# A change to a kernel

A Trainium2 kernel in raw Bass. Each change is traced through the code before it is run; then its result is given, and at the end why.

## The inputs

From the reference program:

~~~python
D_MODEL = 2048
BATCH = 1
SEQ = 256
DEPTH = 1
MOBA_HEADS = 8
MOBA_HEAD_DIM = 128
MOBA_WIDTH = MOBA_HEADS * MOBA_HEAD_DIM
MOBA_BLOCK = 256
MOBA_TOPK = 3
MOBA_Q_CHUNK = 64
PARTIAL_ROPE_DIM = MOBA_HEAD_DIM // 4
MLA_HEADS = 8
MLA_NOPE_DIM = 128
MLA_ROPE_DIM = 64
MLA_V_DIM = 128
MLA_Q_RANK = 512
MLA_KV_RANK = 256
MLA_WIDTH = MLA_HEADS * MLA_V_DIM
MLA_Q_BLOCK = 128
ROPE_THETA = 500000.0
D_FF = -(-8 * D_MODEL // (3 * 256)) * 256
EPS = 1e-6
N_BRANCHES = 2
IN_SIZES = (MOBA_WIDTH, MOBA_WIDTH, MOBA_WIDTH, MLA_Q_RANK, MLA_KV_RANK, MLA_ROPE_DIM, N_BRANCHES * D_MODEL)
IN_COLS = sum(IN_SIZES)
GLA_HEADS = 4
GLA_DK = 128
GLA_DV = 256
GLA_RANK = 16
GLA_TAU = 16.0
GLA_CHUNK = 64
DIFF_HEADS = 4
DIFF_DQK = 128
DIFF_DV = 2 * DIFF_DQK
Q_BLOCK = 128
D_FF_2 = 5632
CONV_W = 3
GLA_QK = GLA_HEADS * GLA_DK
GLA_V = GLA_HEADS * GLA_DV
DIFF_QK = DIFF_HEADS * 2 * DIFF_DQK
DIFF_V = DIFF_HEADS * DIFF_DV
MIX_WIDTH = GLA_V + DIFF_V
IN_COLS_2 = sum(IN_SPLITS)
def setup_inputs(seed=0):
    out = dict(first_inputs(seed))
    for name, value in second_inputs(seed + 1).items():
        if name != "x":
            out[name + "_2"] = value
    return out
def setup_inputs(seed=0):
    import zlib
    import numpy as np
    out = dict(_drawn_inputs(seed))
    spreads = {}
    factors = {'attn_norm': 5.311,
     'q_norm': 8.0,
     'kv_norm': 8.0,
     'b_alpha_2': 2.754,
     'lambda_q1_2': 8.0,
     'conv_b_2': 4.983,
     'ffn_norm': 8.0}
    for name, (base, spread) in spreads.items():
        noise = np.random.default_rng([zlib.crc32(name.encode()), seed]).standard_normal(out[name].shape)
        drawn = base * np.exp(spread * noise) if base else spread * noise
        out[name] = __import__('jax').numpy.asarray(drawn.astype(out[name].dtype))
    for name, factor in factors.items():
        out[name] = (out[name] * factor).astype(out[name].dtype)
    return out
~~~

## The kernel

This version passes the check below. Parts that the changes do not touch are left out, as marked.

~~~python
from contextlib import ExitStack
import numpy as np
import concourse.bass as bass
from concourse import mybir
F32 = mybir.dt.float32
F32R = mybir.dt.float32r
I32 = mybir.dt.int32
ALU = mybir.AluOpType
ACT = mybir.ActivationFunctionType
AX = mybir.AxisListType
ds = bass.ds
P = 128
TT = 2
T = P * TT
W = 512
CK = 2
RING = 4
LEAD = 3
# ... lines 19 to 21 left out
D = 2048
KD = D // P
DT = D // W
DFF = 5632
KF = DFF // P
FT = DFF // W
# ... lines 28 to 57 left out
V_ATT, V_Q, V_KV, V_FFN, V_FIN, V_PRE2, V_PRE3, V_BAL, V_GLA, V_DIF, V_ROWS = 0, 16, 20, 22, 38, 54, 70, 86, 90, 92, 94
V_CW, V_CB = 94, 94 + 3 * KF
V_ALL = V_CB + KF
F_S = (0, 3, 5)
D_S = (4, 7, 10, 13, 16, 19)
D_S2 = (5, 9, 13, 16, 19)
# ... lines 64 to 75 stand in the diff
        return self.g0 + self.forms.index(k)
def places(runs):
    slots, prev, turn = [], [], []
    for order, (n, skips) in zip(PLACES, runs):
        at, start = 0, len(slots)
# ... lines 81 to 91 left out
        self.start, self.i, self.per = start, i, per
    def at(self, k):
        if self.per == 0 or (isinstance(self.i, int) and self.i == 0):
            return self.start + k
        return self.i * self.per + (self.start + k)
# ... lines 97 to 101 left out
        self.i, self.i0, self.per = 0, 0, 0
    def loop(self, i, i0, per):
        self.base, self.k = self.base + self.k, 0
        self.i, self.i0, self.per = i, i0, per
    def end(self, turns):
        assert self.k == self.per, f"the body's chain has {self.k} steps, not {self.per}"
        self.base, self.k, self.per = self.base + turns * self.per, 0, 0
# ... lines 109 to 116 left out
    def step(self, ins):
        self.mark(ins)
        self.join()
# ... lines 120 to 125 left out
    turn, rest = divmod(g - first - step, period)
# ... lines 127 to 131 left out
def two_blocks(nc, a, out):
    ctx = ExitStack()
    with ctx:
# ... lines 135 to 139 left out
        def at(name, word, shape, dt=F32):
            return nc.alloc_sbuf_tensor_at(name, [P] + shape, dt, offset=base + 4 * word)
        xa = [at("xa_hi", A0, [KD, T], F32R), at("xa_lo", A0 + 4096, [KD, T], F32R)]
        xb = [at("xb_hi", B0, [KD, T], F32R), at("xb_lo", B0 + 4096, [KD, T], F32R)]
        ff = [at("ff_hi", A0, [KF, T], F32R), at("ff_lo", A0 + KF * T, [KF, T], F32R)]
        ff_raw = at("ff_raw", A0, [KF, T])
        ff_lo = at("ff_in_place_lo", A0, [KF, T], F32R)
        ff_hi = at("ff_top_hi", A0 + KF * T, [KF, T], F32R)
        f0 = A0 + KF * T
# ... lines 149 to 163 left out
        hres = at("hres", H0, [TT, D])
# ... lines 165 to 180 left out
        lo = at("lo", R0 + 8192, [RING, CK, W], F32R)
# ... lines 182 to 188 stand in the diff
        lmask = at("lmask", m, [LEVELS, P])
# ... lines 190 to 239 left out
        ss_h4, ss_h, rs_h = stat(12, 8), stat(20, 2), stat(22, 2)
# ... lines 241 to 251 left out
        acc = [psum(f"acc{j}", [P, TT, W]) for j in range(2)]
# ... lines 253 to 259 left out
        acc_free = [sem(f"acc_free{j}") for j in range(2)]
        staged = sem("staged")
        turned = sem("turned")
        hi_side = sem("hi_side")
        side = sem("side")
# ... lines 265 to 267 left out
        t1_ok, t2_ok, t3_ok, t4_ok = sem("t1_ok"), sem("t2_ok"), sem("t3_ok"), sem("t4_ok")
        t_hi, t_lo, t_used = sem("t_hi"), sem("t_lo"), sem("t_used")
        xf_sum, xf_hi, xf_lo = sem("xf_sum"), sem("xf_hi"), sem("xf_lo")
        p1_out, v_ok, x_ok, u_ok, y_ok = sem("p1_out"), sem("v_ok"), sem("x_ok"), sem("u_ok"), sem("y_ok")
        tile_sum, gate_ok, ff_out = sem("tile_sum"), sem("gate_ok"), sem("ff_out")
# ... lines 273 to 288 left out
        squares = sem("squares")
        var_ok = sem("var_ok")
        root_ok = sem("root_ok")
        rstd_ok = sem("rstd_ok")
# ... lines 293 to 331 left out
        res_in = sem("res_in")
# ... lines 333 to 346 left out
        w_a, w_b, w_out = rows_of(a["w_branch_a"]), rows_of(a["w_branch_b"]), rows_of(a["w_out"])
        w_gate, w_up, w_down = rows_of(a["w_gate"]), rows_of(a["w_up"]), rows_of(a["w_down"])
        w_o2, w_f2, w_fo2 = rows_of(a["w_o_2"]), rows_of(a["w_ffn_in_2"]), rows_of(a["w_ffn_out_2"])
        PH = {}
# ... lines 351 to 357 stand in the diff
        n_item = 0
        for name, tiles, k, items in order:
            PH[name] = (n_chunk, n_tile, n_item, k // CK)
            n_chunk += tiles * k // CK + (name == "ffn2")
            n_tile += tiles if name != "ga" else 0
            n_item += items
        SQ = dict(x=2, c=3, h=7, f=11, x2=13, m0=17, m1=18, x3=20, g0=24, g1=25)
        X_AT = {1: (1,), 2: (2,), 3: (3,), 4: (4, 5), 5: (6, 7)}
        X3_AT = {5: (4, 5), 6: (6, 7)}
# ... lines 367 to 397 stand in the diff
            if p.wide:
                return tf[:, p.set(k) % 2], tf_raw[:, p.set(k) % 2]
            return td[:, :], td_raw[:, :]
        def gains(row, n=4):
            return [vec[:, row + q:row + q + 1] for q in range(n)]
        def stages(item):
            return 2 * (item + 1)
# ... lines 405 to 410 left out
        def _(sp):
# ... lines 412 to 421 left out
            def tile(n, c0, w, col, k, width=W):
                for c in range(k // CK):
                    load(n, c0 + c, w[:, CK * c:CK * c + CK, ds(col, width)])
# ... lines 425 to 440 left out
            def couple(phase, w1, w2, col1, col2, k, n_pairs):
                n0 = PH[phase][0]
                per = 2 * k // CK
                for i in pairs(sp, n_pairs):
                    n = Count(n0, i, per)
                    tile(n, 0, w1, col1 + i * W, k)
                    tile(n, k // CK, w2, col2 + i * W, k)
# ... lines 448 to 453 left out
            for j in range(4):
# ... lines 455 to 462 stand in the diff
                        c = p.chunk(k, h)
                        slot = f_slot[c]
                        if f_prev[c] is not None:
# ... lines 466 to 472 stand in the diff
            for p in run_b:
# ... lines 474 to 509 left out
        def _(pe):
            def turn(item, src, pair, blocks=4, wait=True):
                if wait:
                    pe.wait_ge(staged, stages(item))
                for kb in range(blocks):
                    for t in range(TT):
                        last = nc.tensor.transpose(mis[pair][:, kb, t * P:(t + 1) * P],
                                                   src[:, t, kb * P:(kb + 1) * P], ident[:, :])
                last.then_inc(turned, 1)
# ... lines 519 to 579 left out
            def tiles_of(tile0, i=0, per=0):
                return Count(tile0 - tile0 % 2, i, per)
# ... lines 582 to 767 left out
            for i in pairs(pe, DT):
                n = Count(n0, i, 2 * per)
                if isinstance(i, int):
                    pe.wait_ge(y_done, MH)
                    tile(n, 0, 8, xb, tiles_of(t0), t0 % 2, beside=lambda c: mla_steps(4 * KD // CK + c))
                    pe.wait_ge(y_done, 2 * MH)
                else:
# ... lines 775 to 791 stand in the diff
                return ((acc[p.par][:, 0, :], acc[p.par][:, 1, :]),
                        (acc[1 - p.par][:, 0, :], acc[1 - p.par][:, 1, :]))
# ... lines 794 to 799 left out
            def touch(p, name, begun):
# ... lines 801 to 803 left out
# ... lines 804 to 818 stand in the diff
                        pe.wait_ge(a_in, turned_out)
                if p.no and name == "q7":
                    pe.wait_ge(x_ok, p.no)
                if p.no and name == "q5":
                    pe.wait_ge(y_ok, p.no)
                    if turned_out:
# ... lines 825 to 831 stand in the diff
                    return [[xf[:, F_S.index(k), j, f, :] for j in range(2)] for f in range(4)]
                if p.run:
                    return [[ef4[:, D_S2.index(k), j, f, :] for j in range(2)] for f in range(4)]
                return [operand(p, 2 * k, 1)] + [[ef[:, D_S.index(k), j, f, :] for j in range(2)] for f in range(3)]
            def strassen(p, k, begun):
# ... lines 837 to 843 left out
                t1, t2, t4 = ([tt[:, j, f, :] for j in range(2)] for f in range(3))
# ... lines 845 to 848 left out
                product(bank_p1, a11, *b11, touch(p, "p1", begun), end)
# ... lines 850 to 857 stand in the diff
# ... lines 858 to 881 left out
            def strip(j):
                return hres[:, :, j * W:(j + 1) * W]
# ... lines 884 to 890 stand in the diff
                        pe.wait_ge(ff_out, n_ffn)
                        turn(i3 - 1, stg, 1)
                    if p is d0 and k % 2 == 0:
                        pe.wait_ge(side, i2 + k // 2 + 1)
# ... lines 895 to 1061 left out
        def _(act):
# ... lines 1063 to 1065 left out
            def split(n, c, width=W):
                slot = (n.start + c) % RING
                act.wait_ge(raw_in[slot], landed(n, c))
                if n.low(c) >= RING:
                    act.wait_ge(chunk_used, n.at(c - RING + 1))
                nc.scalar.activation(hi[:, slot, :, 0:width], raw[:, slot, :, 0:width], ACT.Copy)\
                    .then_inc(hi_ready, 1)
            def root(k, dst):
                act.wait_ge(var_ok, k + 1)
                nc.scalar.activation(dst, dst, ACT.Sqrt).then_inc(root_ok, 1)
# ... lines 1076 to 1086 left out
            def results(n, c):
                act.wait_ge(chunk_used, n.at(c + 1))
            def ev(dst, par, scale, width=W):
                nc.scalar.activation(dst, acc[par][:, 0, 0:width], ACT.Copy, scale=scale)\
# ... lines 1091 to 1102 stand in the diff
                for q in range(4):
                    last = nc.scalar.activation(dst[0][:, 4 * j + q, t * P:(t + 1) * P],
                                                half_bank(h)[:, q * P:(q + 1) * P], ACT.Copy,
                                                scale=vec[:, row + 4 * j + q:row + 4 * j + q + 1])
# ... lines 1107 to 1250 left out
            for i in pairs(act, DT):
                n = Count(n0, i, 2 * per)
                first = isinstance(i, int)
                for c in range(2 * per):
# ... lines 1255 to 1257 left out
                    if first:
                        attention_steps(4 * KD // CK + c, MLA_FIRST, MH, ab, head_out, False)
# ... lines 1260 to 1296 stand in the diff
                if f_prev[c] is None:
                    act.wait_ge(chunk_used, old_use(p, c))
                if k in p.forms and h == 1:
                    act.wait_ge(t3_ok, p.set(k) + 1)
                nc.scalar.activation(wf[:, f_slot[c], 0, :, :], wf_raw[:, f_slot[c], 1, :, :], ACT.Copy)\
                    .then_inc(f_hi, 1)
            def t_hi_of(p, k):
                tt, tr = t_set(p, k)
                act.wait_ge(t4_ok, p.set(k) + 1)
# ... lines 1306 to 1311 stand in the diff
            def ff_copy(m):
                act.wait_ge(turned, i2 + m + 1)
# ... lines 1314 to 1317 left out
            def ff_split_hi(m, run=0):
# ... lines 1319 to 1322 left out
                for q, k in enumerate(D_RUNS[run]):
                    if k // 2 == m:
                        dst, src = (ef4, ef4_raw) if run else (ef, ef_raw)
                        nc.scalar.activation(dst[:, q, 0, :, :], src[:, q, 1, :, :], ACT.Copy).then_inc(ef_hi, 1)
            def p1_copy(p):
                act.wait_ge(t_used, p.set(p.forms[-1]) + 1)
                if p.stage == "ffn2":
# ... lines 1330 to 1337 stand in the diff
            def first_chunks(p):
                f_hi_of(p, 0, 0)
                f_hi_of(p, 0, 1)
                f_hi_of(p, 1, 0)
                if 0 in p.forms:
                    t_hi_of(p, 0)
            def strip_squares(j):
                act.wait_ge(staged, stages(i3 + j))
                act.wait_ge(squares, SQ["h"] + j)
                for t in range(TT):
                    last = square(hres[:, t, j * W:(j + 1) * W], stg2[:, t, :], ss_f4[:, 4 * t + j:4 * t + j + 1])
                last.then_inc(squares, 1)
# ... lines 1350 to 1361 stand in the diff
                f_hi_of(p, 4, 0)
                t_hi_of(p, 3)
# ... lines 1364 to 1379 left out
            for p in (d0, d1):
                for k in range(2, p.nk):
                    if k != 2:
# ... lines 1383 to 1389 stand in the diff
                        ff_split_hi(k // 2 + 1)
# ... lines 1391 to 1545 left out
            for c in range(2 * per):
# ... lines 1547 to 1552 left out
                if c == 9:
                    root(10, rs_x3)
                    act.wait_ge(rstd_ok, 11)
                if c == per + LEAD:
                    results(n, per - 1)
                    for t in range(TT):
# ... lines 1559 to 1565 stand in the diff
                act.wait_ge(tile_sum, 4 * (p.no + 1))
                for src, dst in zip(sums_of(p), (stg, stg2)):
                    for t in range(TT):
                        last = nc.scalar.activation(dst[:, t, :], src[:, t, :], ACT.Copy, scale=rs_x3[:, t:t + 1])
                    last.then_inc(staged, 1)
# ... lines 1571 to 1675 left out
        def _(dve):
            chain = Chain(dve, dve_chain)
            V = nc.vector
            def split(n, c, width=W):
                slot = (n.start + c) % RING
                dve.wait_ge(hi_ready, n.at(c + 1))
                V.tensor_tensor(lo[:, slot, :, 0:width], raw[:, slot, :, 0:width],
                                hi[:, slot, :, 0:width].bitcast(F32), ALU.subtract).then_inc(lo_ready, 1)
# ... lines 1684 to 1690 left out
            def norm4(k, ss4, ss, rs, after):
                dve.wait_ge(squares, after)
                chain.step(V.tensor_reduce(ss, ss4.rearrange("p (t j) -> p t j", t=TT), AX.X, ALU.add))
                norm(k, ss, rs, D, 0)
# ... lines 1695 to 1706 left out
            def results(n, c):
                dve.wait_ge(chunk_used, n.at(c + 1))
# ... lines 1709 to 1901 left out
            def mix(tile_b, col):
                par = (t0 + 1) % 2
                gated(par, stg2, col)
                dve.wait_ge(acc_free[par], tile_b.at(2))
                V.tensor_tensor(stg[:, :, :], stg[:, :, :], stg2[:, :, :], ALU.add).then_inc(staged, 2)
            even = t0 - t0 % 2
            odd = (t0 + 1) - (t0 + 1) % 2
            for i in pairs(dve, DT):
                n = Count(n0, i, 2 * per)
                first = isinstance(i, int)
                for c in range(2 * per):
# ... lines 1913 to 1919 left out
                    if c == 7:
                        if first:
                            for par in range(2):
                                dve.wait_ge(acc_free[par], 2 * ((t0 + 1 - par) // 2))
# ... lines 1924 to 1964 stand in the diff
                chain.mark(V.tensor_tensor(out[FD], a21, a11, ALU.subtract))
# ... lines 1966 to 1987 stand in the diff
# ... lines 1988 to 2004 left out
            def f_lo_of(p, k, h):
                c = p.chunk(k, h)
                dve.wait_ge(f_hi, c + 1)
                V.tensor_tensor(wf[:, f_slot[c], 1, :, :], wf_raw[:, f_slot[c], 1, :, :],
                                wf[:, f_slot[c], 0, :, :].bitcast(F32), ALU.subtract).then_inc(f_lo, 1)
            def t_lo_of(p, k):
                tt, tr = t_set(p, k)
                dve.wait_ge(t_hi, p.set(k) + 1)
                V.tensor_tensor(tt[:, 1, :, :], tr[:, 1, :, :], tt[:, 0, :, :].bitcast(F32), ALU.subtract)\
                    .then_inc(t_lo, 1)
            def strassen(p, k):
                for _ in sums(p, k):
                    pass
                dve.wait_ge(t4_ok, p.set(k) + 1)
                f_lo_of(p, k, 0)
                f_lo_of(p, k, 1)
                t_lo_of(p, k)
            def middle(p):
                du, us = sums_of(p)
                dve.wait_ge(p1_out, p.no + 1)
                V.tensor_tensor(us[:, 0, :], misf[1][:, W:2 * W], du[:, 0, :], ALU.subtract).then_inc(v_ok, 1)
                dve.wait_ge(v_ok, p.no + 1)
                V.tensor_tensor(du[:, 1, :], misf[0][:, W:2 * W], us[:, 0, :], ALU.add).then_inc(x_ok, 1)
                V.tensor_tensor(us[:, 0, :], misf[1][:, 0:W], us[:, 0, :], ALU.add).then_inc(u_ok, 1)
            def middle_end(p):
                du, us = sums_of(p)
                dve.wait_ge(x_ok, p.no + 1)
                V.tensor_tensor(us[:, 1, :], misf[1][:, 0:W], du[:, 1, :], ALU.add).then_inc(y_ok, 1)
            def finish(p):
                du = sums_of(p)[0]
                out = stg if p is e0 else du
                dve.wait_ge(f_used, p.chunk(p.nk - 1, 0) + 1)
                dve.wait_ge(y_ok, p.no + 1)
                V.tensor_tensor(out[:, 0, :], acc[p.par][:, 0, :], du[:, 0, :], ALU.add).then_inc(tile_sum, 1)
                V.tensor_tensor(out[:, 1, :], acc[p.par][:, 1, :], du[:, 1, :], ALU.subtract).then_inc(tile_sum, 1)
            def finish_up(p):
                us = sums_of(p)[1]
                out = stg2 if p is e0 else us
                dve.wait_ge(f_used, p.chunk(p.nk - 1, 1) + 1)
                for t in range(TT):
                    V.tensor_tensor(out[:, t, :], acc[1 - p.par][:, t, :], us[:, t, :], ALU.add).then_inc(tile_sum, 1)
            def gated_up(p):
                dve.wait_ge(gate_ok, p.no + 1)
                dve.wait_ge(tile_sum, 4 * (p.no + 1))
                for t in range(TT):
                    V.scalar_tensor_tensor(stg[:, t, :], usum[:, t, :], rs_h[:, t:t + 1], dsum[:, t, :],
                                           ALU.mult, ALU.mult).then_inc(staged, 1)
            def new_strip(p, h):
                x, j = sums_of(p)[h], 2 * p.i + h
                dve.wait_ge(tile_sum, 4 * p.no + 2 * h + 2)
                for t in range(TT):
                    V.tensor_tensor(hres[:, t, j * W:(j + 1) * W], hres[:, t, j * W:(j + 1) * W], x[:, t, :], ALU.add)\
                        .then_inc(staged, 1)
# ... lines 2058 to 2071 left out
            def ff_split_lo(m, run=0):
# ... lines 2073 to 2075 left out
                for q, k in enumerate(D_RUNS[run]):
                    if k // 2 == m:
                        dve.wait_ge(ef_hi, len(D_S) * run + q + 1)
                        dst, src = (ef4, ef4_raw) if run else (ef, ef_raw)
                        V.tensor_tensor(dst[:, q, 1, :, :], src[:, q, 1, :, :], dst[:, q, 0, :, :].bitcast(F32),
                                        ALU.subtract).then_inc(ef_lo, 1)
# ... lines 2082 to 2101 stand in the diff
                f_lo_of(p, 4, 1)
                strassen(p, 5)
                for k in (6, 7):
                    f_lo_of(p, k, 0)
                    f_lo_of(p, k, 1)
# ... lines 2107 to 2123 stand in the diff
                    ff_split_lo(1)
# ... lines 2125 to 2130 left out
            for p in (d0, d1):
                for k in range(1, p.nk):
# ... lines 2133 to 2139 stand in the diff
                        strassen(p, k)
# ... lines 2141 to 2389 left out
            for c in range(2 * per):
                for h in X3_AT.get(c, ()):
                    x3_lo(h)
# ... lines 2393 to 2401 stand in the diff
                dve.wait_ge(conv_tap, m + 1)
# ... lines 2403 to 2424 left out
            V.engine_nop().then_inc(staged, 2)
            V.engine_nop().then_inc(raw_in[F_OLD2 % RING], 16)
            V.engine_nop().then_inc(hi_ready, 1)
            V.engine_nop().then_inc(lo_ready, 1)
# ... lines 2429 to 2435 stand in the diff
                if p.i > F_FIRST:
# ... lines 2437 to 2528 left out
        def _(pool):
# ... lines 2530 to 2576 left out
            for j in range(3):
                pool.wait_ge(acc_free[(tu + j) % 2], 2 * ((tu + j) // 2 + 1))
            for t in range(TT):
                rotate(qm[:, t, :].rearrange("p (h f) -> p h f", f=NOPE + ROPE)[:, :, NOPE:], t,
# ... lines 2581 to 2591 stand in the diff
# ... lines 2592 to 2635 left out
~~~

## The check

Each version is built for the chip and then run in the instruction-level simulator with its race detector on. The run must end, and the outputs must be finite and agree with the reference within bounds. A version can fail by a data race, a semaphore race, a deadlock, NaN or inf, wrong values, a read of memory that it has not written, or a refusal by the build. The simulator fills memory that was never written with NaN and refuses most reads of bytes that still belong to an earlier tile.

## Change 1, to the kernel above

~~~diff
--- before.py
+++ after.py
@@ -64,12 +64,15 @@
 D_RUNS = (D_S, D_S2)
 PLACES = ((1, 0, 3, 5, 2, 4), (0, 1, 2, 4, 3, 5))
 F_FIRST = 1
+O_S = (3, 5)
+X_ORDER = (1, 2, 0)
+E_S = (5,)
 FD, FE, FF_, FG = 0, 1, 2, 3
 class Pair:
     def __init__(self, no, run, stage, i, nk, forms, c0, g0, t0):
         self.no, self.run, self.stage, self.i, self.nk, self.forms = no, run, stage, i, nk, forms
         self.c0, self.g0, self.t0, self.par = c0, g0, t0, t0 % 2
-        self.wide = stage in ("ffn", "ffn2")
+        self.wide = stage in ("out", "ffn", "ffn2")
     def chunk(self, k, h):
         return self.c0 + 2 * k + h
     def set(self, k):
@@ -182,7 +185,6 @@
         m = M0
         stg = at("stg", m, [TT, W]); m += 1024
         stg2 = at("stg2", m, [TT, W]); m += 1024
-        res = at("res", m, [TT, W])
         dsum_d = at("dsum_d", m, [TT, W])
         a_sb = at("a_sb", m, [4, T])
         conv = at("conv", m, [4, T]); m += 1024
@@ -351,7 +353,7 @@
         order = [
             ("qkv", 6, KD, 0), ("gate0", 4, KD, 0), ("cq", 1, KD, 1), ("ckv", 1, KD, 1),
             ("uq", 3, 4, 0), ("ukv", 4, 2, 0),
-            ("gate1", 4, KD, 0), ("branch", 8, 8, 4), ("out", 4, KD, 4), ("ffn", 2 * F_FIRST, KD, FT),
+            ("gate1", 4, KD, 0), ("branch", 8, 8, 4), ("out", 0, KD, 4), ("ffn", 0, KD, FT),
             ("down", 0, KF, 4), ("in2a", 2, KD, 0), ("ga", 1, CK, 0), ("in2b", NB, KD, 4),
             ("o2", 4, KD, 0), ("ffn2", 2 * F_FIRST, KD, FT), ("down2", 2, KF, 0)]
         n_chunk = n_tile = 0
@@ -367,31 +369,41 @@
         def half_bank(h):
             return misf[h // 2 % 2][:, h % 2 * W:(h % 2 + 1) * W]
         runs, c, g = [[], []], 0, 0
-        for run, stages_of in enumerate((("ffn", "down"), ("ffn2", "down2"))):
+        for run, stages_of in enumerate((("out", "ffn", "down"), ("ffn2", "down2"))):
             tile0 = PH[stages_of[0]][1]
-            for i in range(F_FIRST, FT):
-                p = Pair(sum(map(len, runs)), run, stages_of[0], i, KD // CK, F_S[1:] if i == F_FIRST else F_S, c, g,
-                         tile0)
-                runs[run].append(p)
-                c, g = c + 2 * p.nk, g + len(p.forms)
-            for i in range((DT // 2, 1)[run]):
-                p = Pair(sum(map(len, runs)), run, stages_of[1], i, KF // CK, D_RUNS[run], c, g, tile0)
-                runs[run].append(p)
-                c, g = c + 2 * p.nk, g + len(p.forms)
+            for stage in stages_of:
+                first = F_FIRST if stage == "ffn2" else 0
+                for i in range(first, dict(out=DT // 2, ffn=FT, ffn2=FT, down=DT // 2, down2=1)[stage]):
+                    nk, forms = KD // CK, F_S
+                    if stage in ("down", "down2"):
+                        nk, forms = KF // CK, D_RUNS[run]
+                    elif i == first:
+                        forms = dict(out=O_S, ffn=E_S, ffn2=F_S[1:])[stage]
+                    p = Pair(sum(map(len, runs)), run, stage, i, nk, forms, c, g, tile0)
+                    runs[run].append(p)
+                    c, g = c + 2 * p.nk, g + len(p.forms)
         run_b, run_c = runs
         n_ffn = FT - F_FIRST
+        out0, out1, f0 = run_b[:3]
+        ffn_b = run_b[3:-2]
         d0, d1, e0 = run_b[-2], run_b[-1], run_c[-1]
         ends = [r[-1].chunk(r[-1].nk - 1, 1) + 1 for r in runs]
         F_END = ends[0]
         skips = [d0.chunk(2, 0), d0.chunk(6, 0), d1.chunk(2, 0), d1.chunk(6, 0)]
         f_slot, f_prev, f_turn = places(((ends[0], skips), (ends[1] - ends[0], ())))
-        F_OLD = PH["ffn"][0] + 2 * F_FIRST * KD // CK
+        F_OLD = PH["out"][0]
         F_OLD2 = PH["ffn2"][0] + 2 * F_FIRST * KD // CK
         def last_in(slot, run=0):
             return max(c for c in range(ends[run]) if f_slot[c] == slot) + 1
         def old_use(p, c):
             start = (F_OLD, F_OLD2)[p.run]
             return max(n for n in range(start - RING, start) if n % RING // 2 == f_slot[c] % 2) + 1
+        def evictions(run, par):
+            n = PH["ffn2"][1] + 2 * F_FIRST if run else PH["out"][1]
+            return 2 * len(range(par, n, 2))
+        def forms_due(stage, q):
+            at = ("out", "ffn", "ffn2").index(stage)
+            return len(F_S) * at + (X_ORDER if stage == "out" else range(len(F_S))).index(q) + 1
         def sums_of(p):
             return (dsum, usum) if p.wide else (dsum_d, usum_d)
         def t_set(p, k):
@@ -455,8 +467,6 @@
                 tile(Count(PH["ukv"][0]), j, w_ukv, j * W, 2)
             plain("gate1", w_in, C_GATE + D, KD, 2)
             couple("branch", w_a, w_b, 0, 0, 8, DT)
-            plain("out", w_out, 0, KD, 2)
-            couple("ffn", w_gate, w_up, 0, 0, KD, F_FIRST)
             def pair_chunks(p):
                 for k in range(p.nk):
                     for h in range(2):
@@ -466,7 +476,7 @@
                             sp.wait_ge(f_used, f_prev[c] + 1)
                         else:
                             sp.wait_ge(lo_ready if slot < 2 else chunk_used, old_use(p, c))
-                        w, col = {"ffn": ((w_gate, w_up)[h], p.i * W), "down": (w_down, (2 * p.i + h) * W),
+                        w, col = {"out": (w_out, (2 * p.i + h) * W), "ffn": ((w_gate, w_up)[h], p.i * W), "down": (w_down, (2 * p.i + h) * W),
                                   "ffn2": (w_f2, h * DFF + p.i * W), "down2": (w_fo2, h * W)}[p.stage]
                         sp.dma_start(wf_raw[:, slot, 1, :, :], w[:, CK * k:CK * k + CK, col:col + W])\
                             .then_inc(f_in[slot], 16)
@@ -775,17 +785,7 @@
                     tile(n, 0, 8, xb, tiles_of(t0, i, 2), t0 % 2)
                 tile(n, per, 8, xb, tiles_of(t0 + 1, i, 2), (t0 + 1) % 2, k0=8,
                      hook=None if isinstance(i, int) else {0: lambda: turn(i + (i0 - 1), stg, 0)})
-            i1 = PH["out"][2]
-            n0, t0, _, per = PH["out"]
-            tile(Count(n0), 0, KD, xa, tiles_of(t0), t0 % 2, sides=i0,
-                 hook={4: lambda: turn(i1 - 1, stg, 0)})
-            for j in range(1, DT):
-                tile(Count(n0), j * per, KD, xa, tiles_of(t0 + j), (t0 + j) % 2,
-                     hook={4: lambda j=j: turn(i1 + j - 1, stg, 0)})
-            i2 = PH["ffn"][2]
-            n0, t0, _, per = PH["ffn"]
-            tile(Count(n0), 0, KD, xb, tiles_of(t0), t0 % 2, sides=i1, hook={4: lambda: turn(i2 - 1, stg, 0)})
-            tile(Count(n0), per, KD, xb, tiles_of(t0 + 1), (t0 + 1) % 2)
+            i1, i2 = PH["out"][2], PH["ffn"][2]
             bank_p1, bank_q7 = misf[0][:, 0:W], misf[0][:, W:2 * W]
             bank_q5, bank_q6 = misf[1][:, 0:W], misf[1][:, W:2 * W]
             def results_of(p):
@@ -804,15 +804,17 @@
                 first = p is runs[p.run][0]
                 if name in ("c11", "c21") and not {"c11", "c21"} & (begun - {name}):
                     if first:
-                        pe.wait_ge(acc_free[p.par], 2 * (p.t0 // 2 + 1))
+                        pe.wait_ge(acc_free[p.par], evictions(p.run, p.par))
                     else:
                         pe.wait_ge(tile_sum, 4 * p.no - 2)
                 if name in ("c12", "c22") and not {"c12", "c22"} & (begun - {name}):
                     if first:
-                        pe.wait_ge(acc_free[1 - p.par], 2 * ((p.t0 + 1) // 2 + 1))
+                        pe.wait_ge(acc_free[1 - p.par], evictions(p.run, 1 - p.par))
                     else:
                         pe.wait_ge(tile_sum, 4 * p.no)
-                turned_out = p.i - F_FIRST if p.wide else FT
+                turned_out = FT if not p.wide else max(p.i - F_FIRST, 0) if p.stage != "out" else 0
+                if name == "p1" and p in (out0, f0):
+                    pe.wait_ge(side, i1 if p is out0 else i2)
                 if p.no and name == "p1":
                     pe.wait_ge(p1_out, p.no)
                     if p.run and turned_out:
@@ -825,7 +827,7 @@
                         pe.wait_ge(b_in if p.run else ff_out, turned_out)
                 return True
             def operand(p, kb, t):
-                x = xb if p.wide else [ff_hi, ff_lo]
+                x = xa if p.stage == "out" else xb if p.wide else [ff_hi, ff_lo]
                 return [x[j][:, kb, t * P:(t + 1) * P] for j in range(2)]
             def forms(p, k):
                 if p.wide:
@@ -850,8 +852,8 @@
                 if not late:
                     product(c11, a12, *b21, False, False).then_inc(f_used, 1)
                 pe.wait_ge(f_lo, cb + 1)
-                if p.wide and p.i <= F_FIRST + 1:
-                    pe.wait_ge(xf_lo, len(F_S) * p.run + F_S.index(k) + 1)
+                if p.wide and p.i <= p.run + 1:
+                    pe.wait_ge(xf_lo, forms_due(p.stage, F_S.index(k)))
                 if p in (d0, e0):
                     pe.wait_ge(ef_lo, len(D_S) * p.run + D_RUNS[p.run].index(k) + 1)
                 product(bank_q7, form[FD], *t3, touch(p, "q7", begun), end)
@@ -884,7 +886,21 @@
             for p in run_b:
                 begun = set()
                 for k in range(p.nk):
-                    if p.stage == "ffn" and k == p.nk - 1:
+                    if p is out0 and k == 1:
+                        pe.wait_ge(side, i1 - 1)
+                        turn(i1 - 1, stg, 0)
+                    if p is out0 and k % 2 == 0:
+                        pe.wait_ge(side, i1 - DT + k // 2 + 1)
+                    if p is out1 and k == p.nk - 1:
+                        pe.wait_ge(y_ok, p.no + 1)
+                        for j in range(2):
+                            turn(i1 + j, strip(j), j)
+                    if p is f0 and k % 2 == 0:
+                        pe.wait_ge(side, i1 + k // 2 + 1)
+                    if p is f0 and k == 2:
+                        for j in range(2):
+                            turn(i1 + 2 + j, strip(2 + j), j)
+                    if p in ffn_b and k == p.nk - 1:
                         pe.wait_ge(y_ok, p.no + 1)
                         turn(i2 + p.i - 1, stg, 1)
                     if p is d0 and k == 2:
@@ -1091,12 +1107,6 @@
                     .then_inc(acc_free[par], 1)
             def square(src, dst, total):
                 return nc.scalar.activation(dst, src, ACT.Square, accum_out=total)
-            def keep(item, ss4, j):
-                act.wait_ge(staged, stages(item) - 1)
-                for t in range(TT):
-                    last = square(stg[:, t, :], stg2[:, t, :], ss4[:, 4 * t + j:4 * t + j + 1])
-                last.then_inc(squares, 1)
-                nc.scalar.activation(hres[:, :, j * W:(j + 1) * W], stg[:, :, :], ACT.Copy).then_inc(staged, 1)
             def half_hi(h, halves, dst, turned_ok, hi_ok, row):
                 t, j = halves[h]
                 act.wait_ge(turned_ok, h + 1)
@@ -1260,37 +1270,18 @@
                     if not first and c == 7:
                         side_hi(i + (i0 - 1), xa, i * 4 - 4)
                     split(n, c)
-            i1 = PH["out"][2]
-            n0, t0, _, per = PH["out"]
-            for j in range(DT):
-                for c in range(per):
-                    if c == LEAD and j > 0:
-                        keep(i1 + j - 1, ss_h4, j - 1)
-                    if c == 7 and j == 0:
-                        side_hi(i1 - 1, xa, 4 * (DT - 1))
-                    if c == 7 and j > 0:
-                        side_hi(i1 + j - 1, xb, 4 * (j - 1), gains(V_FFN + 4 * (j - 1)))
-                    split(Count(n0), j * per + c)
-            n0, t0, i2, per = PH["ffn"]
-            n = Count(n0)
-            def x_form_hi(q, run=0):
-                act.wait_ge(xf_sum, len(F_S) * run + q + 1)
+            i1, i2 = PH["out"][2], PH["ffn"][2]
+            def x_form_hi(stage, q):
+                act.wait_ge(xf_sum, forms_due(stage, q))
                 nc.scalar.activation(xf[:, q, 0, :, :], xf_raw[:, q, 1, :, :], ACT.Copy).then_inc(xf_hi, 1)
-            for c in range(2 * per):
-                if c == LEAD:
-                    keep(i2 - 1, ss_h4, DT - 1)
-                    root(2, rs_h)
-                if c == 7:
-                    side_hi(i2 - 1, xb, 4 * (DT - 1), gains(V_FFN + 12))
-                    act.wait_ge(rstd_ok, 3)
-                if c == per + LEAD:
-                    results(n, per - 1)
-                    for t in range(TT):
-                        nc.scalar.activation(stg2[:, t, :], acc[t0 % 2][:, t, :], ACT.Silu,
-                                             scale=rs_h[:, t:t + 1]).then_inc(acc_free[t0 % 2], 1)
-                if c in (10, 12, 14):
-                    x_form_hi((c - 10) // 2)
-                split(n, c)
+            def h_squares(j):
+                act.wait_ge(staged, stages(i1 + j))
+                act.wait_ge(squares, SQ["c"] + j)
+                for t in range(TT):
+                    last = square(hres[:, t, j * W:(j + 1) * W], stg2[:, t, :], ss_h4[:, 4 * t + j:4 * t + j + 1])
+                last.then_inc(squares, 1)
+            def h_hi(j):
+                side_hi(i1 + j, xb, 4 * j, gains(V_FFN + 4 * j), pair=j % 2)
             def f_hi_of(p, k, h):
                 c = p.chunk(k, h)
                 act.wait_ge(f_in[f_slot[c]], 16 * f_turn[c])
@@ -1306,6 +1297,7 @@
                 nc.scalar.activation(tt[:, 0, :, :], tr[:, 1, :, :], ACT.Copy).then_inc(t_hi, 1)
             def gates_on(p):
                 act.wait_ge(tile_sum, 4 * p.no + 2)
+                act.wait_ge(rstd_ok, 3)
                 for t in range(TT):
                     last = nc.scalar.activation(dsum[:, t, :], dsum[:, t, :], ACT.Silu, scale=rs_h[:, t:t + 1])
                 last.then_inc(gate_ok, 1)
@@ -1330,8 +1322,10 @@
                     act.wait_ge(staged, stages(PH["ffn2"][2] + p.i - 1))
                 elif p is e0:
                     act.wait_ge(ff_out, 2 * FT)
-                elif p.stage == "ffn":
+                elif p in ffn_b:
                     act.wait_ge(staged, stages(i2 + p.i - 1))
+                elif p in (out1, f0):
+                    act.wait_ge(staged, stages(i1 + 2 * p.no - 2))
                 elif p is d1:
                     act.wait_ge(staged, stages(i3 + 1))
                 nc.scalar.activation(sums_of(p)[0][:, 0, :], misf[0][:, 0:W], ACT.Copy).then_inc(p1_out, 1)
@@ -1350,12 +1344,68 @@
             def x2_hi(j, pair):
                 side_hi(i3 + j, xb, 4 * j, [gfin[:, 4 * j + q:4 * j + q + 1] for q in range(4)], pair=pair)
             i3 = PH["down"][2]
-            first_chunks(run_b[0])
-            f_hi_of(run_b[0], 1, 1)
-            f_hi_of(run_b[0], 2, 0)
-            for p in run_b[:n_ffn]:
-                if p.no:
-                    gates_on(run_b[p.no - 1])
+            for k in range(3):
+                f_hi_of(out0, k, 0)
+                f_hi_of(out0, k, 1)
+            side_hi(i1 - 1, xa, 4 * (DT - 1))
+            x_form_hi("out", 1)
+            f_hi_of(out0, 3, 0)
+            f_hi_of(out0, 3, 1)
+            f_hi_of(out0, 4, 0)
+            t_hi_of(out0, 3)
+            x_form_hi("out", 2)
+            f_hi_of(out0, 4, 1)
+            f_hi_of(out0, 5, 0)
+            f_hi_of(out0, 5, 1)
+            f_hi_of(out0, 6, 0)
+            t_hi_of(out0, 5)
+            x_form_hi("out", 0)
+            for k, h in ((6, 1), (7, 0), (7, 1)):
+                f_hi_of(out0, k, h)
+            p1_copy(out0)
+            first_chunks(out1)
+            for k, h in ((1, 1), (2, 0), (2, 1), (3, 0), (3, 1), (4, 0)):
+                f_hi_of(out1, k, h)
+            t_hi_of(out1, 3)
+            f_hi_of(out1, 4, 1)
+            h_squares(0)
+            f_hi_of(out1, 5, 0)
+            f_hi_of(out1, 5, 1)
+            f_hi_of(out1, 6, 0)
+            t_hi_of(out1, 5)
+            h_squares(1)
+            for k, h in ((6, 1), (7, 0), (7, 1)):
+                f_hi_of(out1, k, h)
+            p1_copy(out1)
+            f_hi_of(f0, 0, 0)
+            h_hi(0)
+            f_hi_of(f0, 0, 1)
+            h_hi(1)
+            for k, h in ((1, 0), (1, 1), (2, 0), (2, 1), (3, 0)):
+                f_hi_of(f0, k, h)
+            h_hi(2)
+            f_hi_of(f0, 3, 1)
+            h_hi(3)
+            f_hi_of(f0, 4, 0)
+            x_form_hi("ffn", 0)
+            f_hi_of(f0, 4, 1)
+            x_form_hi("ffn", 1)
+            h_squares(2)
+            x_form_hi("ffn", 2)
+            f_hi_of(f0, 5, 0)
+            f_hi_of(f0, 5, 1)
+            f_hi_of(f0, 6, 0)
+            t_hi_of(f0, 5)
+            h_squares(3)
+            root(2, rs_h)
+            for k, h in ((6, 1), (7, 0), (7, 1)):
+                f_hi_of(f0, k, h)
+            p1_copy(f0)
+            first_chunks(run_b[3])
+            f_hi_of(run_b[3], 1, 1)
+            f_hi_of(run_b[3], 2, 0)
+            for p in ffn_b:
+                gates_on(run_b[p.no - 1])
                 f_hi_of(p, 2, 1)
                 f_hi_of(p, 3, 0)
                 f_hi_of(p, 3, 1)
@@ -1383,7 +1433,7 @@
                         f_hi_of(p, k, 0)
                     f_hi_of(p, k, 1)
                     if p is d0 and k == 2:
-                        gates_on(run_b[n_ffn - 1])
+                        gates_on(ffn_b[-1])
                     if p is d0 and k == 5:
                         ff_copy(FT - 1)
                     if p is d0 and k % 2 == 0 and k // 2 + 1 < FT:
@@ -1559,7 +1609,7 @@
                         nc.scalar.activation(stg[:, t, :], acc[t0 % 2][:, t, :], ACT.Copy,
                                              scale=rs_x3[:, t:t + 1]).then_inc(acc_free[t0 % 2], 1)
                 if c in (11, 13, 15):
-                    x_form_hi((c - 11) // 2, 1)
+                    x_form_hi("ffn2", (c - 11) // 2)
                 if c >= RING:
                     split(n, c)
             def scaled(p):
@@ -1924,41 +1974,14 @@
                         results(n, per - 1)
                         gated(t0 % 2, stg, i * W)
                     split(n, c)
-            def add(item, n, c, par, old):
-                results(n, c)
-                for t in range(TT):
-                    V.tensor_tensor(stg[:, t, :], acc[par][:, t, :], old[:, t, :], ALU.add).then_inc(acc_free[par], 1)
-                V.engine_nop().then_inc(staged, 1)
-            i1 = PH["out"][2]
-            n0, t1, _, per = PH["out"]
-            for j in range(DT):
-                for c in range(per):
-                    if c == LEAD and j == 0:
-                        results(Count(n0), -1)
-                        mix(Count(odd + 2 * (DT - 1)), D + (DT - 1) * W)
-                    if c == LEAD and j > 0:
-                        dve.wait_ge(res_in, 16 * j)
-                        add(i1 + j - 1, Count(n0), j * per - 1, (t1 + j - 1) % 2, res)
-                    if c == 7 and j == 0:
-                        side_lo(i1 - 1, xa, 4 * (DT - 1))
-                    if c == 7 and j > 0:
-                        side_lo(i1 + j - 1, xb, 4 * (j - 1), gains(V_FFN + 4 * (j - 1)))
-                    split(Count(n0), j * per + c)
-            n0, t0, i2, per = PH["ffn"]
-            def swiglu(n, gate_tiles):
-                par = (t0 + 1) % 2
-                dve.wait_ge(acc_free[t0 % 2], gate_tiles)
-                results(n, -1)
-                for t in range(TT):
-                    V.scalar_tensor_tensor(stg[:, t, :], acc[par][:, t, :], rs_h[:, t:t + 1], stg2[:, t, :],
-                                           ALU.mult, ALU.mult).then_inc(acc_free[par], 1)
-                V.engine_nop().then_inc(staged, 2)
-            n = Count(n0)
-            def x_forms(q):
-                k = F_S[q]
+            i1, i2 = PH["out"][2], PH["ffn"][2]
+            def x_forms(stage, q):
+                k, x, n = F_S[q], xa if stage == "out" else xb, forms_due(stage, q)
+                if n > 1:
+                    dve.wait_ge(xf_sum, n - 1)
                 tmp = usum[:, 0, :].rearrange("p (a b) -> p a b", a=2)
-                chain.step(V.tensor_tensor(tmp, xb[0][:, 2 * k:2 * k + 2, :].bitcast(F32),
-                                           xb[1][:, 2 * k:2 * k + 2, :].bitcast(F32), ALU.add))
+                chain.step(V.tensor_tensor(tmp, x[0][:, 2 * k:2 * k + 2, :].bitcast(F32),
+                                           x[1][:, 2 * k:2 * k + 2, :].bitcast(F32), ALU.add))
                 a11, a21 = (tmp[:, 0, t * P:(t + 1) * P] for t in range(2))
                 a12, a22 = (tmp[:, 1, t * P:(t + 1) * P] for t in range(2))
                 out = [xf_raw[:, q, 1, j, :] for j in range(4)]
@@ -1966,22 +1989,10 @@
                 chain.step(V.tensor_tensor(out[FE], a21, a22, ALU.subtract))
                 chain.step(V.tensor_tensor(out[FF_], a22, out[FD], ALU.subtract))
                 V.tensor_tensor(out[FG], a12, out[FF_], ALU.subtract).then_inc(xf_sum, 1)
-            def x_form_lo(q, run=0):
-                dve.wait_ge(xf_hi, len(F_S) * run + q + 1)
+            def x_form_lo(stage, q):
+                dve.wait_ge(xf_hi, forms_due(stage, q))
                 V.tensor_tensor(xf[:, q, 1, :, :], xf_raw[:, q, 1, :, :], xf[:, q, 0, :, :].bitcast(F32), ALU.subtract)\
                     .then_inc(xf_lo, 1)
-            for c in range(2 * per):
-                if c == LEAD:
-                    dve.wait_ge(res_in, 16 * DT)
-                    add(i2 - 1, n, -1, (t0 - 1) % 2, res)
-                    norm4(2, ss_h4, ss_h, rs_h, SQ["h"])
-                if c == 7:
-                    side_lo(i2 - 1, xb, 4 * (DT - 1), gains(V_FFN + 12))
-                if c in (9, 11, 13):
-                    x_forms((c - 9) // 2)
-                if c in (11, 13, 15):
-                    x_form_lo((c - 11) // 2)
-                split(n, c)
             def sums(p, k):
                 ca, cb, g = p.chunk(k, 0), p.chunk(k, 1), p.set(k)
                 sa, sb, tr = f_slot[ca], f_slot[cb], t_set(p, k)[1]
@@ -2082,20 +2093,99 @@
             def x2_lo(j, pair):
                 side_lo(i3 + j, xb, 4 * j, [gfin[:, 4 * j + q:4 * j + q + 1] for q in range(4)], pair=pair)
             i3 = PH["down"][2]
-            f_lo_of(run_b[0], 0, 0)
-            dve.wait_ge(acc_free[t0 % 2], 2 * (t0 // 2 + 1))
+            def h_lo(j):
+                side_lo(i1 + j, xb, 4 * j, gains(V_FFN + 4 * j), pair=j % 2)
+            def to_next(p):
+                after = run_b[p.no + 1]
+                more = sums(after, 0)
+                next(more)
+                middle_end(p)
+                next(more)
+                dve.wait_ge(t4_ok, after.set(0) + 1)
+                f_lo_of(after, 0, 0)
+                f_lo_of(after, 0, 1)
+                f_lo_of(after, 1, 0)
+                t_lo_of(after, 0)
+                finish(p)
+                finish_up(p)
+            f_lo_of(out0, 0, 0)
+            f_lo_of(out0, 0, 1)
             results(Count(F_OLD), -1)
-            for t in range(TT):
-                V.scalar_tensor_tensor(stg[:, t, :], acc[(t0 + 1) % 2][:, t, :], rs_h[:, t:t + 1], stg2[:, t, :],
-                                       ALU.mult, ALU.mult).then_inc(acc_free[(t0 + 1) % 2], 1)
-            V.engine_nop().then_inc(staged, 2)
-            f_lo_of(run_b[0], 0, 1)
-            f_lo_of(run_b[0], 1, 0)
-            for p in run_b[:n_ffn]:
+            mix(Count(odd + 2 * (DT - 1)), D + (DT - 1) * W)
+            f_lo_of(out0, 1, 0)
+            f_lo_of(out0, 1, 1)
+            x_forms("out", 1)
+            f_lo_of(out0, 2, 0)
+            f_lo_of(out0, 2, 1)
+            side_lo(i1 - 1, xa, 4 * (DT - 1))
+            x_form_lo("out", 1)
+            strassen(out0, 3)
+            x_forms("out", 2)
+            f_lo_of(out0, 4, 0)
+            f_lo_of(out0, 4, 1)
+            x_form_lo("out", 2)
+            strassen(out0, 5)
+            x_forms("out", 0)
+            f_lo_of(out0, 6, 0)
+            f_lo_of(out0, 6, 1)
+            x_form_lo("out", 0)
+            f_lo_of(out0, 7, 0)
+            f_lo_of(out0, 7, 1)
+            middle(out0)
+            to_next(out0)
+            f_lo_of(out1, 1, 1)
+            f_lo_of(out1, 2, 0)
+            dve.wait_ge(res_in, 16)
+            new_strip(out0, 0)
+            f_lo_of(out1, 2, 1)
+            strassen(out1, 3)
+            new_strip(out0, 1)
+            f_lo_of(out1, 4, 0)
+            f_lo_of(out1, 4, 1)
+            strassen(out1, 5)
+            for k in (6, 7):
+                f_lo_of(out1, k, 0)
+                f_lo_of(out1, k, 1)
+            middle(out1)
+            middle_end(out1)
+            f_lo_of(f0, 0, 0)
+            h_lo(0)
+            finish(out1)
+            f_lo_of(f0, 0, 1)
+            finish_up(out1)
+            f_lo_of(f0, 1, 0)
+            h_lo(1)
+            new_strip(out1, 0)
+            f_lo_of(f0, 1, 1)
+            new_strip(out1, 1)
+            f_lo_of(f0, 2, 0)
+            f_lo_of(f0, 2, 1)
+            f_lo_of(f0, 3, 0)
+            h_lo(2)
+            f_lo_of(f0, 3, 1)
+            h_lo(3)
+            dve.wait_ge(side, i1 + 1)
+            x_forms("ffn", 0)
+            f_lo_of(f0, 4, 0)
+            dve.wait_ge(side, i1 + 2)
+            x_forms("ffn", 1)
+            x_form_lo("ffn", 0)
+            f_lo_of(f0, 4, 1)
+            dve.wait_ge(side, i1 + 3)
+            x_forms("ffn", 2)
+            x_form_lo("ffn", 1)
+            x_form_lo("ffn", 2)
+            strassen(f0, 5)
+            norm4(2, ss_h4, ss_h, rs_h, SQ["h"])
+            for k in (6, 7):
+                f_lo_of(f0, k, 0)
+                f_lo_of(f0, k, 1)
+            middle(f0)
+            to_next(f0)
+            for p in ffn_b:
                 f_lo_of(p, 1, 1)
                 f_lo_of(p, 2, 0)
-                if p.no:
-                    gated_up(run_b[p.no - 1])
+                gated_up(run_b[p.no - 1])
                 f_lo_of(p, 2, 1)
                 strassen(p, 3)
                 f_lo_of(p, 4, 0)
@@ -2107,17 +2197,7 @@
                 middle(p)
                 after = run_b[p.no + 1]
                 if after.stage == "ffn":
-                    more = sums(after, 0)
-                    next(more)
-                    middle_end(p)
-                    next(more)
-                    dve.wait_ge(t4_ok, after.set(0) + 1)
-                    f_lo_of(after, 0, 0)
-                    f_lo_of(after, 0, 1)
-                    f_lo_of(after, 1, 0)
-                    t_lo_of(after, 0)
-                    finish(p)
-                    finish_up(p)
+                    to_next(p)
                 else:
                     middle_end(p)
                     ff_split_lo(0)
@@ -2133,7 +2213,7 @@
                     if k == 1:
                         f_lo_of(p, 1, 1)
                         if p is d0:
-                            gated_up(run_b[n_ffn - 1])
+                            gated_up(ffn_b[-1])
                         else:
                             new_strip(d0, 1)
                     elif k in p.forms:
@@ -2393,9 +2473,9 @@
                 if c == 9:
                     norm(10, ss_x3, rs_x3, D, SQ["x3"])
                 if c in (10, 12, 14):
-                    x_forms((c - 10) // 2)
+                    x_forms("ffn2", (c - 10) // 2)
                 if c in (12, 14):
-                    x_form_lo((c - 12) // 2, 1)
+                    x_form_lo("ffn2", (c - 12) // 2)
                 if c >= RING:
                     split(n, c)
             def taps(m, shift):
@@ -2429,7 +2509,7 @@
             V.engine_nop().then_inc(chunk_used, 1)
             f_lo_of(run_c[0], 0, 1)
             f_lo_of(run_c[0], 1, 0)
-            x_form_lo(2, 1)
+            x_form_lo("ffn2", 2)
             for p in run_c[:n_ffn]:
                 f_lo_of(p, 1, 1)
                 f_lo_of(p, 2, 0)
@@ -2581,11 +2661,7 @@
                        MH, ROPE // 2, 1, [qr[:, t, :].rearrange("p (h f) -> p h f", f=ROPE)])
             G_.engine_nop().then_inc(roped, 1)
             pool.wait_ge(y_done, 2 * MH)
-            for j in range(DT):
-                if j:
-                    pool.wait_ge(staged, stages(PH["out"][2] + j - 1) - 1)
-                pool.dma_start(res[:, :, :], a["x"][0].rearrange("(t p) n -> p t n", p=P)[:, :, j * W:(j + 1) * W])\
-                    .then_inc(res_in, 16)
+            pool.dma_start(hres[:, :, :], a["x"][0].rearrange("(t p) n -> p t n", p=P)).then_inc(res_in, 16)
             pool.wait_ge(f_used, F_END)
             pool.dma_start(gfbc[:, :], a["final_norm"].partition_broadcast(P)).then_inc(gbc_in, 16)
             for k, name in enumerate(("lambda_q1_2", "lambda_q2_2", "lambda_k1_2", "lambda_k2_2")):
~~~

### Trace

1. The diff in order.
- Constants `O_S`, `X_ORDER`, `E_S`; `wide` now covers "out".
- The `res` tile is removed.
- `order` gives out and ffn 0 tiles. Items stay 4 and `FT`.
- Pair list: `out0`, `out1`, `f0`, ten in `ffn_b`, `d0`, `d1`. `F_OLD` moves to `PH["out"][0]`. `evictions` and `forms_due` are new.
- SP: plain and couple loads dropped; "out" weights go through the `wf` slots.
- PE: the out and ffn tiles go; touch waits, operand choice and turns into `mis[0]`/`mis[1]` are added.
- ACT: `keep` is dropped; `h_squares`, `h_hi` and a hand-written order for three pairs are added.
- DVE: `add` and `swiglu` are dropped; `to_next`, `h_lo` and a hand-written order are added.
- Pool: one DMA of x into `hres` instead of four into `res`.

2. Counts. Removed chunks: out 4·8 = 32 and ffn 2·8 = 16, so 48, a multiple of `RING`. Six tiles go, three per parity, so later tile parity holds. `evictions(1, par)` with t0 = 10 gives len(range(0,12,2)) = 6 tiles, 12 increments; the old `2*(10//2+1)` is also 12. Items: `i2 = i1 + 4`, four `new_strip` calls give 2 `staged` each, and eleven `gated_up` calls give 2 each. The counts agree.

3. Form semaphores. "out" issues q = 1, 2, 0 with dues 1, 2, 3; "ffn" dues are 4, 5, 6; "ffn2" 7, 8, 9. PE: `out0` k=3 waits `xf_lo` 1, k=5 waits 2; `out1` k=0 waits 3; `f0` k=5 waits 6; the next pair k=0 waits 4. All are reachable. Can `x_forms("ffn", 0)` overwrite forms that `out1` still reads? DVE has by then passed `finish(out1)`, which waits `f_used` of chunk (7,0), after the last form product at k=5.

4. Does `x_forms("out", 1)` read `xa` before its low part is there? It reads blocks 6 and 7, item i1-3. There is no explicit `side` wait, but `results(Count(F_OLD), -1)` precedes it: PE used the last branch chunk, whose split DVE issued behind the earlier `side_lo`. Form q=2 reads blocks 10 and 11, item i1-2, also before that split. For ffn the three `dve.wait_ge(side, ...)` lines give items 0, 1 and 2 for k = 0, 3, 5.

5. PSUM turns. `out0` k=1 waits `side` i1-1, then turns into `mis[0]`; `p1` first starts at k=3 and waits `side` i1. At `out1` k=7, `y_ok` 2 means q5, q6, q7 and the p1 copy are consumed before both strips turn. `f0` k=2 waits `side` i1+2 before strips 2 and 3 reuse both tiles; its only form, k=5, waits `side` i2 before p1. In `ffn_b`, pair i has turned items 0 to i-2, and `max(p.i - F_FIRST, 0)` = i-1. These bank uses are ordered.

6. Cycle test, `out0`. PE k=0 needs `f_lo` 1 and 2 and the last `acc_free`. DVE issues both splits, then `mix`, which needs only old chunks. PE k=1 turns item i1-1; ACT, after six `f_hi`, takes `side_hi`; DVE takes `side_lo` after `f_lo(2,1)`. ACT `x_form_hi("out",1)` needs DVE's earlier `x_forms`. `f_hi(3,1)` needs `t3_ok` from `strassen(out0,3)`, whose predecessor `x_form_lo("out",1)` already has its `xf_hi`. The k=5 round repeats this order. No cycle shows.

7. Cycle test, `out1` and `f0`. `h_lo(0)` stands before `finish(out1)`, and needs the turn at `out1` k=7, which needs only `y_ok`, issued earlier. PE at `f0` k=0 needs `side` i1+1 and `tile_sum` 6; both come. At k=2 it needs `staged` from both `new_strip(out1, ...)`, issued before `f_lo(f0,2,0)`. ACT meets `h_hi(2)` after `f_hi(3,0)`, and DVE's `h_lo(2)` follows `f_lo(f0,3,0)`. `x_form_lo("ffn",0)` comes after `x_forms("ffn",1)`, so ACT's order 0, (4,1), 1 meets no hold. `norm4` waits `squares` 7, from `h_squares(3)`, and `root(2)` follows it. No cycle.

8. Squares and scratch. `h_squares(j)` waits `squares` 3+j and adds one, ending at 7 = `SQ["h"]`. It writes `stg2` after `staged` 2·(i1+1), past `mix`'s use. `gates_on` now waits `rstd_ok` 3 before `rs_h`. Closed.

9. Reuse of `dsum`. `p1_copy(out1)` waits `stages(i1)`, so strip 0's read is over; `p1_copy(f0)` waits `stages(i1 + 2)`, strip 2. DVE rewrites `usum` in `middle` behind its wait on `p1_out`, which comes after its own reads for the pair before. `ffn_b` with i=1 waits `stages(i2)`, the gated product of `f0`. Ordered.

10. Are `xa` and the wide buffers apart? "out" reads `xa` while `xf`, `tf`, `dsum` and `usum` are written. `ff_raw` starts at `A0` with KF·T = 11264 words, covering all 8192 of `xa`, and is filled while ffn pairs use those buffers. They therefore cannot lie in `xa`; the same simultaneous life separates them from `xb` and `hres`.

11. Older tenants of the wide buffers. The first `x_forms` and sums stand behind `mix` on DVE, and ACT's writes follow from them or from `p1_copy`. The gates' last read is in `mix`, so it precedes them. `f0` rebinding an offset name comes after the allocations shown.

12. The `hres` DMA starts at `pool.wait_ge(y_done, 2 * MH)`, much earlier than the old first write in `keep`. Does another live tensor share `H0`, such as the gates that `mix` still reads? The allocations at lines 149 to 180 are left out, so printed lines show no overlap. Its consumer is closed: `dve.wait_ge(res_in, 16)` before `new_strip(out0, 0)`, and the Trainium skill's DMA page takes the full 16 as all data landed. Shape [P, TT, D] matches `hres`.

13. Weights slots. `old_use` from the new `F_OLD` keeps the raw/hi/lo pairing: SP waits `lo_ready` for slots 0 and 1 and `chunk_used` for the rest, and ACT waits `chunk_used` before overwriting. The slot map is left out, but takes its counts from `ends` and `skips`.

14. Weighing. Counts, banks and queue orders close on every traced trip. The riskiest new access is the early whole-x DMA into `hres`; its reads are closed by `res_in` 16, and its region's former tenant is only guarded by `y_done`, in lines not printed. The forecast is a pass, with a data race at `hres` as the chief alternative.

Verdict before the run: it passes the check (chance of passing: 66 in 100).

### Result

The version deadlocked.

~~~text
DeadlockException: Deadlock detected!
simulate(): machine quiescent with 45 timeline(s) still parked — deadlock:
  core 0 I-15132: parked on SemWait { wait: SyncWait { sync_type: semaphore, id: 132, ant_name: Some("t3_ok"), wait_mode: sem_ge_imm, wait_value: Some(8), wait_reg: None }, receive_overhead_ns: 8 }
  core 0 I-18728: parked on SemWait { wait: SyncWait { sync_type: semaphore, id: 146, ant_name: Some("gate_ok"), wait_mode: sem_ge_imm, wait_value: Some(3), wait_reg: None }, receive_overhead_ns: 11 }
  core 0 I-22298: parked on SemWait { wait: SyncWait { sync_type: semaphore, id: 129, ant_name: Some("f_used"), wait_mode: sem_ge_imm, wait_value: Some(296), wait_reg: None }, receive_overhead_ns: 8 }
  core 0 I-5035: parked on SemWait { wait: SyncWait { sync_type: semaphore, id: 128, ant_name: Some("f_lo"), wait_mode: sem_ge_imm, wait_value: Some(54), wait_reg: None }, receive_overhead_ns: 29 }
[cut]
~~~

## Trying a fix

The wait for `gate_ok` 3 is DVE's in `gated_up(run_b[2])`, where `p.no + 1` is 3 for `f0`. Only `gates_on` is printed raising `gate_ok`, once per gated pair. The change puts `out0` and `out1` before `f0` in `run_b`, so `f0` has `no` 2, yet ACT's first call of `gates_on` is for `f0` and brings the count to 1. DVE stops before `f_lo_of(p, 2, 1)` and `strassen(p, 3)` of `run_b[3]`. That pair has `c0` 48 and `g0` 6, so PE lacks `f_lo` 54 (chunk 53) and ACT lacks `t3_ok` 8 (set 7). `f_used` 296 is Pool's wait for `F_END`; the rest is cut. The wait must count gated pairs alone. `p.i + 1` does, since ffn now starts at `i` 0. The printed `tile_sum`, `p1_out`, `v_ok`, `x_ok` and `y_ok` rise for every pair and rightly keep `p.no`.

~~~diff
--- before.py
+++ after.py
@@ -2056,5 +2056,5 @@
                     V.tensor_tensor(out[:, t, :], acc[1 - p.par][:, t, :], us[:, t, :], ALU.add).then_inc(tile_sum, 1)
             def gated_up(p):
-                dve.wait_ge(gate_ok, p.no + 1)
+                dve.wait_ge(gate_ok, p.i + 1)
                 dve.wait_ge(tile_sum, 4 * (p.no + 1))
                 for t in range(TT):
~~~

`f0` now waits for `gate_ok` 1, the pairs of `ffn_b` for 2 to 11, and ACT calls `gates_on` eleven times in that order, the last time in `d0`. Each wait names exactly its own gate. No storage or other count moves. The risk is what the stop hid: left-out lines of the ffn loop or of block two that still index by `p.no` or `n_ffn`, and a race on `hres`. A pass is somewhat likelier than not. Chance of passing: 66 in 100.

The patched version passed the check.

The run confirms the renumbered wait as the fault and shows no second one behind it; the patched version was not run on a chip. The patch cures the deadlock: `p.i + 1` is the number of `gates_on` calls due for each ffn pair of `run_b`. It adds no order and gives up no part of the change. The printed lines show no other wait to mend.

## Why change 1 failed

A wait on a counter has to ask for the number of increments made to that counter, not for an index that also counts members which never raise it. `gates_on` raises `gate_ok` once per gate pair. Before the change the first ffn pair was `run_b[0]`, so `p.no + 1` equalled that number; only this numbering protected the unchanged line in `gated_up`. A chip would hang too: no later increment can come, and the Trainium skill's hang page lists unsatisfiable semaphore waits as a cause.

The trace in hindsight. No step visited the `gate_ok` wait in `gated_up`, a printed line that the diff leaves alone while renumbering `p.no`. Step 2 counted "eleven `gated_up` calls give 2 each" for `staged`, and step 8 checked only `rstd_ok` in `gates_on`. The cycle tests in steps 6 and 7 stop at `f0`, and step 9 takes the gated product of `f0` as something that will happen. Setting the wait for `f0` against the single `.then_inc(gate_ok, 1)` per call would have shown the gap.

Step 2's t0 = 10 is not the kernel's value: the printed tiles before ffn2 alone exceed it. The equality of `evictions` with the old formula holds for any t0, so the conclusion stands. Step 7's statement that the turn at `out1` k=7 needs only `y_ok` is short by one wait: `turn` also waits `staged`, which DVE's two `new_strip(out0, ...)` calls raise before that `y_ok`, so no cycle comes of it. Step 14's claim that counts close on every traced trip left `gate_ok` out. The doubt over the `hres` DMA in step 12 concerns lines that the patched version keeps, and that version passed the check.

To carry over. When a change renumbers a list, for instance by putting new members ahead of old ones, recompute every unchanged wait built on that number against the increments of its own semaphore, since a counter raised only by some members no longer matches the index.
